# A change to a kernel

A Trainium2 kernel in Tile for eight cores. Each change is traced through the code before it is run; then its result is given, and at the end why.

## The inputs

From the reference program:

~~~python
D_MODEL = 1024
BATCH = 1
SEQ = 512
DEPTH = 1
MOBA_HEADS = 8
MOBA_HEAD_DIM = 64
MOBA_BLOCK = 256
MOBA_TOPK = 3
MOBA_QCHUNK = 64
SWA_Q_HEADS = 8
SWA_KV_HEADS = 2
SWA_HEAD_DIM = 64
SWA_WINDOW = 128
SWA_BLOCK = 128
MEM_HEADS = 4
MEM_HEAD_DIM = 128
MEM_LEN = 256
NUM_BUCKETS = 32
MAX_EXACT = NUM_BUCKETS // 2
REL_MAX_DISTANCE = 128
N_SELF_HEADS = MOBA_HEADS + SWA_Q_HEADS
FFN_HIDDEN = 2816
CONV_WIDTH = 3
RMS_EPS = 1e-6
MOBA_W = MOBA_HEADS * MOBA_HEAD_DIM
SWA_QW = SWA_Q_HEADS * SWA_HEAD_DIM
SWA_KVW = SWA_KV_HEADS * SWA_HEAD_DIM
MEM_W = MEM_HEADS * MEM_HEAD_DIM
IN_SPLITS = (MOBA_W, MOBA_W, MOBA_W, SWA_QW, SWA_KVW, SWA_KVW, MEM_W, D_MODEL, D_MODEL, D_MODEL)
IN_WIDTH = 3 * MOBA_W + SWA_QW + 2 * SWA_KVW + MEM_W + 3 * D_MODEL
kernel_name = "hybrid_moba_swa_mem_convffn"
_drawn_inputs = setup_float32
def setup_float32(seed: int = 0) -> dict:
    key = jax.random.key(0)
    ks = jax.random.split(key, 20)
    L, D, F = DEPTH, D_MODEL, FFN_HIDDEN
    return {
        "x": _normal(ks[0], (BATCH, SEQ, D), 1.0),
        "mem": _normal(ks[1], (BATCH, MEM_LEN, D), 1.0),
        "norm_mix_pre": 1.0 + _normal(ks[2], (L, D), 0.05),
        "norm_mix_post": 1.0 + _normal(ks[3], (L, D), 0.05),
        "norm_ffn_pre": 1.0 + _normal(ks[4], (L, D), 0.05),
        "norm_ffn_post": 1.0 + _normal(ks[5], (L, D), 0.05),
        "norm_mem": 1.0 + _normal(ks[6], (L, D), 0.05),
        "w_in": _normal(ks[7], (L, D, IN_WIDTH), D ** -0.5),
        "rel_bias": _normal(ks[8], (NUM_BUCKETS, N_SELF_HEADS), 0.3),
        "swa_sinks": _normal(ks[9], (L, SWA_Q_HEADS), 1.0),
        "w_mem_kv": _normal(ks[10], (L, D, 2 * MEM_W), D ** -0.5),
        "w_branch_moba": _normal(ks[11], (L, MOBA_W, D), MOBA_W ** -0.5),
        "w_branch_swa": _normal(ks[12], (L, SWA_QW, D), SWA_QW ** -0.5),
        "w_branch_mem": _normal(ks[13], (L, MEM_W, D), MEM_W ** -0.5),
        "w_out": _normal(ks[14], (L, D, D), D ** -0.5),
        "w_ffn_up": _normal(ks[15], (L, D, 2 * F), D ** -0.5),
        "ffn_conv_w": _normal(ks[16], (L, CONV_WIDTH, 2 * F), CONV_WIDTH ** -0.5),
        "ffn_conv_b": _normal(ks[17], (L, 2 * F), 0.02),
        "w_ffn_down": _normal(ks[18], (L, F, D), F ** -0.5),
    }
def setup_float32(seed=0):
    import zlib
    import numpy as np
    out = dict(_drawn_inputs(seed))
    spreads = {}
    factors = {'ffn_conv_b': 3.461}
    for name, (base, spread) in spreads.items():
        noise = np.random.default_rng([zlib.crc32(name.encode()), seed]).standard_normal(out[name].shape)
        drawn = base * np.exp(spread * noise) if base else spread * noise
        out[name] = __import__('jax').numpy.asarray(drawn.astype(out[name].dtype))
    for name, factor in factors.items():
        out[name] = (out[name] * factor).astype(out[name].dtype)
    return out
def setup_inputs():
    return {k: jnp.asarray(v).astype(jnp.bfloat16) for k, v in setup_float32(0).items()}
~~~

## The kernel

This version passes the check below.

~~~python
import math
import ml_dtypes
import numpy as np
import concourse.bass as bass
from concourse import mybir
BF = mybir.dt.bfloat16
F32 = mybir.dt.float32
ACTF = mybir.ActivationFunctionType
ALU = mybir.AluOpType
AX = mybir.AxisListType
MASK = -1.0e30
EPS = 1e-6
def input_shard_spec():
    return {"x": (None, ("core_a", "core_b", "hbm"), None), "mem": (None, ("core_a", "core_b", "hbm"), None)}
def _bucket(n):
    n = max(n, 0)
    if n < 16:
        return n
    v = np.float32(np.log(np.float32(n) / np.float32(16)).astype(np.float32)) / np.float32(math.log(8.0)) * np.float32(16)
    return min(16 + int(v), 31)
def _onehots():
    oh = np.zeros((33, 1024), np.float32)
    for m in range(640):
        d = 511 - m
        oh[_bucket(d) if d >= 0 else 32, m] = 1.0
    for m in range(384):
        d = 255 - m
        oh[_bucket(d) if 0 <= d < 128 else 32, 640 + m] = 1.0
    return oh.astype(ml_dtypes.bfloat16)
def kernel(tc, ins, outs):
    nc = tc.nc
    out = outs[0]
    RG = [list(range(8))]
    from contextlib import ExitStack
    with ExitStack() as es:
        pool = es.enter_context(tc.sbuf_pool(name="sb", bufs=1))
        wk = es.enter_context(tc.sbuf_pool(name="wk", bufs=2))
        pmm = es.enter_context(tc.psum_pool(name="pmm", bufs=4))
        ptp = es.enter_context(tc.psum_pool(name="ptp", bufs=2))
        pac = es.enter_context(tc.psum_pool(name="pac", bufs=2))
        dpool = es.enter_context(tc.tile_pool(name="dr", bufs=1, space=bass.MemoryType.DRAM))
        sy = nc.sync
        eye = np.eye(128, dtype=np.float32)
        ident_d = nc.inline_tensor(np.concatenate([eye, eye[::-1]], 1).astype(ml_dtypes.bfloat16), name="ident_c")
        oh_d = nc.inline_tensor(_onehots(), name="onehot_c")
        win = ins["w_in"][0]
        def wslice(src, off, n):
            return src[:, bass.ds(off, n)].rearrange("(k p) c -> p k c", p=128)
        def gate(load, dep):
            tc.add_manual_dep(load.ins, dep.ins.name, mybir.DependencyInfo(mybir.DependencyClass.Sync, mybir.DependencyReason.DATA), reason="load order")
            return load
        class Ordered:
            def __init__(self, eng):
                self.eng = eng
            def __getattr__(self, name):
                f = getattr(self.eng, name)
                def call(*a, **k):
                    return tc.keep_in_program_order(f(*a, **k))
                return call
        te, ve, ac_ = Ordered(nc.tensor), nc.vector, nc.scalar
        sa = nc.scalar
        xm = pool.tile([96, 1024], BF, name="xm")
        sy.dma_start(out=xm[0:64, :], in_=ins["x"][0])
        sa.dma_start(out=xm[64:96, :], in_=ins["mem"][0])
        pid = sy.partition_id()
        ident = pool.tile([128, 256], BF, name="ident")
        sa.dma_start(out=ident[:], in_=ident_d[:, :])
        gr = pool.tile([40, 128], BF, name="gr")
        rb = pool.tile([33, 16], BF, name="rb")
        ve.memset(rb[:], MASK)
        epst = pool.tile([128, 1], F32, name="epst")
        ve.memset(epst[:], EPS)
        wz = pool.tile([128, 512], BF, name="wz")
        ve.memset(wz[:], 0.0)
        ones = pool.tile([128, 128], BF, name="ones")
        ve.memset(ones[:], 1.0)
        def preload(func, src):
            dm = wk.tile([128, 1], F32, name="dm", bufs=2)
            ac_.activation(dm[0:src.shape[0]], src, func, scale=0.0)
        preload(ACTF.Sqrt, epst[:])
        nc.gpsimd.dma_start(out=rb[0:32, :], in_=ins["rel_bias"][:, :])
        oh = pool.tile([33, 1024], BF, name="oh")
        nc.gpsimd.dma_start(out=oh[:], in_=oh_d[:, :])
        for i, nm in enumerate(["norm_mix_pre", "norm_mem"]):
            nc.gpsimd.dma_start(out=gr[8 * i:8 * i + 8, :], in_=ins[nm][0].rearrange("(k p) -> k p", p=128))
        def warm(lhsT, n):
            pw = pac.tile([128, 512], F32, name="acc")
            for _ in range(n):
                te.matmul(pw[0:lhsT.shape[1]], lhsT, wz[:], start=True, stop=True)
        warm(wz[:, 0:128], 7)
        jrev = ident[:, 128:256]
        ident = ident[:, 0:128]
        kvh = pid // 4
        mh = pid // 2
        wA = pool.tile([128, 8, 128], BF, name="wA")
        wB = pool.tile([128, 8, 128], BF, name="wB")
        wV = pool.tile([128, 8, 128], BF, name="wV")
        sy.dma_start(out=wA[:, :, 0:64], in_=wslice(win, pid * 64, 64))
        sy.dma_start(out=wA[:, :, 64:128], in_=wslice(win, pid * 64 + 1536, 64))
        sy.dma_start(out=wB[:, :, 0:64], in_=wslice(win, pid * 64 + 512, 64))
        sy.dma_start(out=wB[:, :, 64:128], in_=wslice(win, kvh * 64 + 2048, 64))
        Tsw = pool.tile([128, 257], BF, name="Tsw")
        hTs = [pool.tile([128, 4, 512], BF, name=f"hT{i}") for i in range(2)]
        mT = pool.tile([128, 8, 256], BF, name="mT")
        bo = pool.tile([128, 9, 3, 64], BF, name="bo")
        sg = pool.tile([128, 24, 64], BF, name="sg")
        h2 = pool.tile([128, 8, 8, 64], BF, name="h2")
        ac = [pool.tile([128, 8, 64], BF, name=f"ac{j}") for j in range(3)]
        og = pool.tile([64, 2, 8, 512], BF, name="og")
        cc = es.enter_context(tc.collective(replica_groups=RG, shared_outs=[t[:] for t in (*hTs, mT, bo, sg, h2, og, *ac)], sems=13))
        sems = list(cc.sems)
        gc = pool.tile([128, 40], F32, name="gc")
        pg = ptp.tile([128, 128], BF, name="tp")
        te.transpose(pg[:, 0:16], gr[0:16], ident[0:16, 0:16])
        ve.tensor_copy(gc[:, 0:16], pg[:, 0:16])
        def gcol(i):
            return gc[:, 8 * i:8 * i + 8]
        U = pool.tile([16, 1024], BF, name="U")
        for c in range(2):
            pu = pmm.tile([128, 512], F32, name="mm")
            te.matmul(pu[0:16, :], rb[:], oh[:, 512 * c:512 * c + 512], start=True, stop=True)
            if c == 0:
                ac_.copy(U[:, 512 * c:512 * c + 512], pu[0:16, :])
            else:
                ve.tensor_copy(U[:, 512 * c:512 * c + 512], pu[0:16, :])
        ud = dpool.tile([16, 1024], BF, name="ud")
        sa.dma_start(out=ud[:], in_=U[:])
        Tmb = pool.tile([128, 512], BF, name="Tmb")
        ssa = pool.tile([96, 1], F32, name="ssa")
        ssb = pool.tile([96, 1], F32, name="ssb")
        junk = pool.tile([96, 1024], BF, name="junk")
        ac_.activation(junk[:, 0:512], xm[:, 0:512], ACTF.Square, accum_out=ssa[:])
        ve.scalar_tensor_tensor(junk[:, 512:1024], xm[:, 512:1024], 1.0, xm[:, 512:1024], op0=ALU.mult, op1=ALU.mult, accum_out=ssb[:])
        ve.tensor_tensor(ssa[:], ssa[:], ssb[:], op=ALU.add)
        ssr = pool.tile([96, 1], F32, name="ssr")
        ac_.activation(ssr[:], ssa[:], ACTF.Sqrt, bias=epst[0:96], scale=1.0 / 1024)
        ve.reciprocal(ssa[:], ssr[:])
        dg0 = pool.tile([96, 96], BF, name="dg0")
        ve.tensor_scalar(dg0[:], ident[0:96, 0:96], ssa[:], None, op0=ALU.mult)
        preload(ACTF.Exp, ssr[:])
        ho = pool.tile([128, 8, 64], BF, name="ho")
        mo = pool.tile([128, 8, 32], BF, name="mo")
        pts = []
        hos = []
        for i in range(2):
            ps = ptp.tile([128, 4, 96], F32, name="tp")
            pts.append(ps)
            for k in range(4):
                kk = 4 * i + k
                te.matmul(ps[:, k], xm[:, 128 * kk:128 * kk + 128], dg0[:], start=True, stop=True)
            hos.append(ve.tensor_tensor(ho[:, 4 * i:4 * i + 4], ps[:, :, 0:64], gcol(0)[:, 4 * i:4 * i + 4].unsqueeze(2).to_broadcast([128, 4, 64]), op=ALU.mult))
            n = cc.remote_dma_broadcast_einops(hTs[i][:], ho[:, 4 * i:4 * i + 4], remote_sem=sems[9 + i], repeat="R p k f -> S p k (R f)")
            cc.wait_inc(sems[9 + i], n, acquire=[hTs[i][:]])
        for i in range(2):
            mv = ve.tensor_tensor(mo[:, 4 * i:4 * i + 4], pts[i][:, :, 64:96], gcol(1)[:, 4 * i:4 * i + 4].unsqueeze(2).to_broadcast([128, 4, 32]), op=ALU.mult)
        n = cc.remote_dma_broadcast_einops(mT[:], mo[:], remote_sem=sems[11], repeat="R p k f -> S p k (R f)")
        cc.wait_inc(sems[11], n, acquire=[mT[:]])
        gate(sy.dma_start(out=wV[:, :, 0:64], in_=wslice(win, pid * 64 + 1024, 64)), hos[1])
        sy.dma_start(out=wV[:, :, 64:128], in_=wslice(win, kvh * 64 + 2176, 64))
        us = ud[bass.ds(pid + 8, 1), 640:896]
        sy.dma_start(out=Tsw[:, 0:256], in_=bass.AP(us.tensor, us.offset, [[1, 128], [1, 256]]))
        sy.dma_start(out=Tsw[:, 256:257], in_=ins["swa_sinks"][0:1, bass.ds(pid, 1)].to_broadcast([128, 1]))
        um = ud[bass.ds(pid, 1), 0:512]
        sy.dma_start(out=Tmb[:], in_=bass.AP(um.tensor, um.offset, [[1, 128], [1, 512]]))
        wG = pool.tile([128, 8, 384], BF, name="wG")
        gate(sy.dma_start(out=wG[:], in_=wslice(win, pid * 384 + 2816, 384)), mv)
        wQm = pool.tile([128, 8, 128], BF, name="wQm")
        sy.dma_start(out=wQm[:], in_=wslice(win, mh * 128 + 2304, 128))
        wKm = pool.tile([128, 8, 128], BF, name="wKm")
        sy.dma_start(out=wKm[:], in_=wslice(ins["w_mem_kv"][0], mh * 128, 128))
        wVm = pool.tile([128, 8, 64], BF, name="wVm")
        sy.dma_start(out=wVm[:], in_=wslice(ins["w_mem_kv"][0], pid * 64 + 512, 64))
        for i, nm in enumerate(["norm_mix_post", "norm_ffn_pre", "norm_ffn_post"]):
            sy.dma_start(out=gr[16 + 8 * i:24 + 8 * i, :], in_=ins[nm][0].rearrange("(k p) -> k p", p=128))
        cr = pool.tile([4, 2, 352], BF, name="cr")
        JW = [128, 128, 96]
        for hv in range(2):
            o = pid * 352 + hv * 2816
            sy.dma_start(out=cr[0:3, hv], in_=ins["ffn_conv_w"][0][:, bass.ds(o, 352)])
            sy.dma_start(out=cr[3:4, hv], in_=ins["ffn_conv_b"][0:1, bass.ds(o, 352)])
        wbr = pool.tile([128, 3, 4, 1024], BF, name="wbr", tag="wbr")
        wo = pool.tile([128, 8, 1024], BF, name="wo", tag="wo")
        wu = pool.tile([128, 8, 2, 352], BF, name="wu")
        wdr = ins["w_ffn_down"][0].rearrange("(r c) d -> r c d", c=352)
        wd = [None, None, None]
        def l_wbr(b, nm, dep):
            for h in range(2):
                gate(sy.dma_start(out=wbr[:, b, 2 * h:2 * h + 2], in_=ins[nm][0].rearrange("(k p) c -> p k c", p=128)[:, 2 * h:2 * h + 2]), dep)
        def l_wo(kk, dep):
            gate(sy.dma_start(out=wo[:, 2 * kk:2 * kk + 2], in_=ins["w_out"][0].rearrange("(k p) c -> p k c", p=128)[:, 2 * kk:2 * kk + 2]), dep)
        def l_wu(hv, dep):
            gate(sy.dma_start(out=wu[:, :, hv], in_=wslice(ins["w_ffn_up"][0], pid * 352 + hv * 2816, 352)), dep)
        def l_wd(j, tag, rhs, dep):
            if wd[j] is None:
                wd[j] = pool.tile([128, 8, 1024], BF, name=f"wd{j}", tag=tag)
            for rh in rhs:
                gate(sy.dma_start(out=wd[j][0:JW[j], 2 * rh:2 * rh + 2], in_=wdr[2 * rh:2 * rh + 2, 128 * j:128 * j + JW[j], :].rearrange("r p d -> p r d")), dep)
        warm(ho[:, 0:2].rearrange("p k f -> p (k f)"), 4)
        px = ptp.tile([128, 8, 64], BF, name="tp")
        for k in range(8):
            te.transpose(px[:, k], xm[0:64, 128 * k:128 * k + 128], ident[0:64, 0:64])
        xoT = pool.tile([128, 8, 64], BF, name="xoT")
        ve.tensor_copy(xoT[:], px[:])
        def hT(k):
            return hTs[k // 4][:, k % 4, :]
        def hTt(k, t):
            return hTs[k // 4][:, k % 4, 128 * t:128 * t + 128]
        qT = pool.tile([128, 512], BF, name="qT")
        kT = pool.tile([128, 512], BF, name="kT")
        vv = pool.tile([128, 4, 128], BF, name="vv")
        pq = pmm.tile([128, 512], F32, name="mm")
        pk = pmm.tile([128, 512], F32, name="mm")
        for kh in range(2):
            for p, w in ((pq, wA), (pk, wB)):
                for k in range(4 * kh, 4 * kh + 4):
                    te.matmul(p[:], w[:, k], hT(k), start=(k == 0), stop=(k == 7))
        ac_.mul(qT[:], pq[:], 0.125)
        ve.tensor_copy(kT[:], pk[:])
        pv = pmm.tile([128, 4, 128], F32, name="mm")
        for t in range(4):
            for k in range(8):
                te.matmul(pv[:, t], hTt(k, t), wV[:, k], start=(k == 0), stop=(k == 7))
        ac_.copy(vv[:], pv[:])
        oT = pool.tile([64, 8, 3, 64], BF, name="oT")
        qm = pool.tile([128, 512], BF, name="qm")
        km = pool.tile([128, 256], BF, name="km")
        vm = pool.tile([128, 2, 64], BF, name="vm")
        sgs = pool.tile([128, 3, 512], BF, name="sgs")
        def st_a(b, i):
            ps = pmm.tile([128, 512], F32, name="mm")
            extra, scale = 0, 1.0
            if b == 1:
                lo = max(0, i - 1)
                w = 128 * (i - lo + 1)
                extra = 1
                te.matmul(ps[:, 0:w + 1], jrev, Tsw[:, 256 - w:257], start=True, stop=False)
                te.matmul(ps[:, 0:w], qT[64:128, 128 * i:128 * i + 128], kT[64:128, 128 * lo:128 * i + 128], start=False, stop=True)
            elif b == 0:
                w = 128 * (i + 1)
                te.matmul(ps[:, 0:w], jrev, Tmb[:, 512 - w:512], start=True, stop=False)
                te.matmul(ps[:, 0:w], qT[0:64, 128 * i:128 * i + 128], kT[0:64, 0:w], start=False, stop=True)
            else:
                w = 256
                scale = 1.0 / math.sqrt(128.0)
                te.matmul(ps[:, 0:256], qm[:, 128 * i:128 * i + 128], km[:], start=True, stop=True)
            nm = wk.tile([128, 1], F32, name="nm", bufs=6)
            ve.tensor_reduce(nm[:], ps[:, 0:w + extra], axis=AX.X, op=ALU.max, negate=True)
            if scale != 1.0:
                ve.tensor_scalar(nm[:], nm[:], scale, None, op0=ALU.mult)
            rsum = wk.tile([128, 1], F32, name="rsum", bufs=6)
            P = wk.tile([128, 513], BF, name="P", bufs=4)
            ex = ac_.activation(P[:, 0:w + extra], ps[:, 0:w + extra], ACTF.Exp, bias=nm[:], scale=scale, accum_out=rsum[:])
            return [b, i, w // 128, P, rsum, None, ex]
        def st_b(st, ev):
            b, i, nb, P, rsum, _, _ = st
            rinv = wk.tile([128, 1], F32, name="rinv", bufs=3)
            ve.reciprocal(rinv[:], rsum[:])
            dg = wk.tile([128, 128], BF, name="dg", bufs=2)
            ve.tensor_scalar(dg[:], ident, rinv[:], None, op0=ALU.mult)
            pt = ptp.tile([128, 4, 128], F32, name="tp")
            for j in range(nb):
                te.matmul(pt[:, j], P[:, 128 * j:128 * j + 128], dg[:], start=True, stop=True)
            PT = wk.tile([128, 4, 128], BF, name="PT", bufs=4)
            if ev:
                ac_.copy(PT[:, 0:nb], pt[:, 0:nb])
            else:
                ve.tensor_copy(PT[:, 0:nb], pt[:, 0:nb])
            st[5] = PT
        pos = {}
        def st_c(st):
            b, i, nb, _, _, PT, _ = st
            if i == 0:
                pos[b] = pac.tile([64, 512], F32, name="acc")
            po = pos[b]
            for j in range(nb):
                if b == 1:
                    v = vv[:, max(0, i - 1) + j, 64:128]
                elif b == 0:
                    v = vv[:, j, 0:64]
                else:
                    v = vm[:, j]
                te.matmul(po[:, 128 * i:128 * i + 128], v, PT[:, j], start=(j == 0), stop=(j == nb - 1))
            if i == 3:
                held["ev"] = ve.tensor_scalar(oT[:, :, b, :], po[:].rearrange("p (s f) -> p s f", s=8), 0.5, None, op0=ALU.mult)
                src = oT[:, :, b, :]
                n = 0
                for p0, s0 in ((0, 1), (64, 0)):
                    n += cc.remote_dma_broadcast_einops(bo[p0:p0 + 64, s0:s0 + 8, b, :], src, remote_sem=sems[b], rearrange="R p S f -> S p R f")
                cc.wait_inc(sems[b], n, acquire=[bo[:, :, b, :]])
        held = {}
        def f_mq(h):
            if h == 0:
                held["mq"] = pmm.tile([128, 512], F32, name="mm")
            pq = held["mq"]
            for k in range(4 * h, 4 * h + 4):
                te.matmul(pq[:], wQm[:, k], hT(k), start=(k == 0), stop=(k == 7))
            if h == 1:
                ac_.copy(qm[:], pq[:])
        def f_mk():
            pk = pmm.tile([128, 256], F32, name="mm")
            for k in range(8):
                te.matmul(pk[:], wKm[:, k], mT[:, k], start=(k == 0), stop=(k == 7))
            ve.tensor_copy(km[:], pk[:])
        def f_mv():
            pv = pmm.tile([128, 2, 64], F32, name="mm")
            for t in range(2):
                for k in range(8):
                    te.matmul(pv[:, t], mT[:, k, 128 * t:128 * t + 128], wVm[:, k], start=(k == 0), stop=(k == 7))
            ve.tensor_copy(vm[:], pv[:])
        def f_gate(b, h):
            if h == 0:
                held["g"] = pmm.tile([128, 512], F32, name="mm")
            p = held["g"]
            for k in range(4 * h, 4 * h + 4):
                te.matmul(p[:], wG[:, k, 128 * b:128 * b + 128], hT(k), start=(k == 0), stop=(k == 7))
            if h == 1:
                ac_.activation(sgs[:, b], p[:], ACTF.Tanh, scale=0.5)
        def f_gsend():
            n = 0
            for b in range(3):
                n += cc.remote_dma_broadcast_einops(sg[:].rearrange("p (r b) f -> p r b f", b=3)[:, :, b, :], sgs[:, b].rearrange("p (s f) -> p s f", s=8), remote_sem=sems[3], rearrange="R p S f -> S p R f")
            cc.wait_inc(sems[3], n, acquire=[sg[:]])
        cw = pool.tile([128, 24], F32, name="cw")
        def f_small():
            pg2 = ptp.tile([128, 128], BF, name="tp")
            te.transpose(pg2[:, 0:40], gr[0:40], ident[0:40, 0:40])
            ve.tensor_copy(gc[:, 16:40], pg2[:, 16:40])
            pg3 = ptp.tile([128, 32], BF, name="tp")
            for hv in range(2):
                for j in range(3):
                    c0 = hv * 12 + j * 4
                    te.transpose(pg3[0:JW[j], c0:c0 + 4], cr[:, hv, 128 * j:128 * j + JW[j]], ident[0:4, 0:4])
            pg3v = pg3[:, 0:24].rearrange("p (h j c) -> p h j c", h=2, j=3)
            cwv = cw[:].rearrange("p (h j c) -> p h j c", h=2, j=3)
            ve.tensor_copy(cwv[:, :, 0:2], pg3v[:, :, 0:2])
            ve.tensor_copy(cwv[0:96, :, 2], pg3v[0:96, :, 2])
        tmp = {}
        def branch(b):
            p = pmm.tile([128, 8, 64], F32, name="mm")
            for d in range(8):
                for j in range(4):
                    te.matmul(p[:, d], wbr[:, b, j, 128 * d:128 * d + 128], bo[:, 2 * j + 1, b, :], start=(j == 0), stop=(j == 3))
            t = wk.tile([128, 8, 64], F32, name="mgt", tag="tf", bufs=6)
            ve.scalar_tensor_tensor(t[:], sg[:, 8 * b:8 * b + 8, :], 1.0, p[:], op0=ALU.add, op1=ALU.mult)
            tmp[b] = t
        blocks = [(b, i) for b in (1, 0, 2) for i in range(4)]
        fill = {0: lambda: f_gate(1, 0), 1: lambda: f_gate(1, 1), 2: lambda: f_gate(0, 0), 3: lambda: f_gate(0, 1), 4: lambda: f_mq(0), 5: lambda: f_mq(1),
                6: f_mk, 7: f_mv, 8: lambda: f_gate(2, 0), 9: lambda: f_gate(2, 1), 10: f_gsend, 11: f_small}
        ldl = {0: lambda d: l_wbr(1, "w_branch_swa", d), 1: lambda d: l_wbr(0, "w_branch_moba", d), 3: lambda d: l_wbr(2, "w_branch_mem", d),
               5: lambda d: l_wo(0, d), 6: lambda d: l_wo(1, d), 7: lambda d: l_wo(2, d), 8: lambda d: l_wo(3, d)}
        sts = []
        for s in range(len(blocks) + 3):
            if s < len(blocks):
                sts.append(st_a(*blocks[s]))
                if s in ldl:
                    ldl[s](sts[s][6])
            if s in fill:
                fill[s]()
            if 0 <= s - 2 < len(blocks):
                st_b(sts[s - 2], s % 2)
            if s - 2 == len(blocks) - 1:
                preload(ACTF.Sqrt, sts[-1][5][:, 0, 0:1])
            if s >= 3:
                st_c(sts[s - 3])
                if s == 10:
                    l_wu(0, held["ev"])
        l_wu(1, held["ev"])
        l_wd(0, "wd0", range(4), held["ev"])
        branch(1)
        branch(0)
        t01 = wk.tile([128, 8, 64], F32, name="mgt", tag="tf", bufs=6)
        ve.tensor_tensor(t01[:], tmp[1][:], tmp[0][:], op=ALU.add)
        mg = pool.tile([128, 8, 64], BF, name="mg")
        py = pac.tile([128, 8, 64], F32, name="acc")
        for h in range(2):
            p = pmm.tile([128, 4, 64], F32, name="mm")
            for d in range(4):
                for j in range(4):
                    bm = te.matmul(p[:, d], wbr[:, 2, j, 512 * h + 128 * d:512 * h + 128 * d + 128], bo[:, 2 * j + 1, 2, :], start=(j == 0), stop=(j == 3))
            t = wk.tile([128, 4, 64], F32, name="mgu", tag="tu", bufs=2)
            ve.scalar_tensor_tensor(t[:], sg[:, 16 + 4 * h:20 + 4 * h, :], 1.0, p[:], op0=ALU.add, op1=ALU.mult)
            mgi = ve.tensor_tensor(mg[:, 4 * h:4 * h + 4], t01[:, 4 * h:4 * h + 4], t[:], op=ALU.add)
        for h in range(2):
            for d in range(8):
                for k in range(4 * h, 4 * h + 4):
                    wom = te.matmul(py[:, d], wo[:, k, 128 * d:128 * d + 128], mg[:, k], start=(h == 0 and d == 0 and k == 0), stop=(h == 1 and d == 7 and k == 7), skip_group_check=True)
        def rms_bcast(src):
            sq = wk.tile([128, 8, 64], BF, name="sq")
            ac_.activation(sq[:], src, ACTF.Square)
            pn = ptp.tile([128, 64], F32, name="tp")
            for k in range(8):
                te.matmul(pn[:], ones[:], sq[:, k], start=(k == 0), stop=(k == 7))
            r = wk.tile([128, 64], F32, name="rb_")
            ac_.activation(r[:], pn[:], ACTF.Sqrt, bias=epst[:], scale=1.0 / 1024)
            held["r"] = r
            rb16 = wk.tile([128, 64], BF, name="rc_")
            with nc.allow_low_precision(reason="bf16 row scale"):
                ve.reciprocal(rb16[:], r[:])
            return rb16[:].unsqueeze(1).to_broadcast([128, 8, 64])
        def gb(i):
            return gcol(i).unsqueeze(2).to_broadcast([128, 8, 64])
        pgm = wk.tile([128, 8, 64], BF, name="pgm")
        x1 = pool.tile([128, 8, 64], BF, name="x1")
        r = rms_bcast(py[:])
        ve.tensor_tensor(pgm[:], py[:], gb(2), op=ALU.mult)
        ve.tensor_tensor(pgm[:], pgm[:], r, op=ALU.mult)
        x1i = ve.tensor_tensor(x1[:], pgm[:], xoT[:], op=ALU.add)
        r = rms_bcast(x1[:])
        preload(ACTF.Gelu_apprx_tanh, held["r"][:, 0:1])
        hg = wk.tile([128, 8, 64], BF, name="pgm")
        ve.tensor_tensor(hg[:], x1[:], gb(3), op=ALU.mult)
        h2o = pool.tile([128, 8, 64], BF, name="h2o")
        hi = ve.tensor_tensor(h2o[:], hg[:], r, op=ALU.mult)
        n = cc.remote_dma_broadcast_einops(h2[:].rearrange("p r k f -> p r (k f)"), h2o[:].rearrange("p k f -> p (k f)"), remote_sem=sems[4], repeat="R p f -> S p R f")
        cc.wait_inc(sems[4], n, acquire=[h2[:]])
        l_wd(1, "wo", range(4), hi)
        l_wd(2, "wbr", range(4), hi)
        warm(h2o[:, 0:2].rearrange("p k f -> p (k f)"), 10)
        x1T = pool.tile([64, 1024], BF, name="x1T")
        for j in range(3):
            w = JW[j]
            ts = []
            for hv in range(2):
                p = pmm.tile([128, 512], F32, name="mm")
                for k in range(8):
                    te.matmul(p[0:w], wu[:, k, hv, 128 * j:128 * j + w], h2[:, :, k, :], start=(k == 0), stop=(k == 7))
                c0 = hv * 12 + j * 4
                t = wk.tile([128, 512], F32, name="cv", tag="tf", bufs=6)
                ac_.activation(t[0:w], p[0:w], ACTF.Identity, bias=cw[0:w, c0 + 3:c0 + 4], scale=cw[0:w, c0 + 2:c0 + 3])
                ve.scalar_tensor_tensor(t[0:w, 1:512], p[0:w, 0:511], cw[0:w, c0 + 1:c0 + 2], t[0:w, 1:512], op0=ALU.mult, op1=ALU.add)
                ve.scalar_tensor_tensor(t[0:w, 2:512], p[0:w, 0:510], cw[0:w, c0:c0 + 1], t[0:w, 2:512], op0=ALU.mult, op1=ALU.add)
                ts.append(t)
            g = wk.tile([128, 512], F32, name="gl", tag="tf", bufs=6)
            ac_.activation(g[0:w], ts[0][0:w], ACTF.Gelu_apprx_tanh)
            a = wk.tile([128, 512], BF, name="aa")
            ve.tensor_tensor(a[0:w], g[0:w], ts[1][0:w], op=ALU.mult)
            n = cc.remote_dma_broadcast_einops(ac[j][0:w], a[0:w].rearrange("p (s f) -> p s f", s=8), remote_sem=sems[5 + j], rearrange="R p S f -> S p R f")
            cc.wait_inc(sems[5 + j], n, acquire=[ac[j][:]])
        preload(ACTF.Sqrt, g[0:96, 0:1])
        p2 = pac.tile([128, 8, 64], F32, name="acc")
        for j in range(3):
            w = JW[j]
            if j == 2:
                pf = ptp.tile([64, 8, 128], BF, name="tp")
                for k in range(8):
                    te.transpose(pf[:, k], x1[:, k], ident)
                ac_.copy(x1T[:], pf[:].rearrange("p k f -> p (k f)"))
            for d in range(8):
                for R in range(8):
                    te.matmul(p2[:, d], wd[j][0:w, R, 128 * d:128 * d + 128], ac[j][0:w, R], start=(j == 0 and R == 0 and d == 0), stop=(j == 2 and R == 7 and d == 7), skip_group_check=True)
        sq = wk.tile([128, 8, 64], BF, name="sq")
        ac_.activation(sq[:], p2[:], ACTF.Square)
        yg = wk.tile([128, 8, 64], BF, name="pgm")
        ve.tensor_tensor(yg[:], p2[:], gb(4), op=ALU.mult)
        pn = pac.tile([64, 1], F32, name="acc")
        for k in range(8):
            te.matmul(pn[:], sq[:, k], ones[:, 0:1], start=(k == 0), stop=(k == 7))
        rt = pool.tile([64, 1], F32, name="rt")
        ac_.activation(rt[:], pn[:], ACTF.Sqrt, bias=epst[0:64], scale=1.0 / 1024)
        ve.reciprocal(rt[:], rt[:])
        fo = pool.tile([64, 2, 512], BF, name="fo")
        for h in range(2):
            pf = ptp.tile([64, 4, 128], BF, name="tp")
            for k in range(4):
                te.transpose(pf[:, k], yg[:, 4 * h + k], ident)
            ve.scalar_tensor_tensor(fo[:, h], pf[:].rearrange("p k f -> p (k f)"), rt[:], x1T[:, 512 * h:512 * h + 512], op0=ALU.mult, op1=ALU.add)
            n = cc.remote_dma_broadcast_einops(og[:, h], fo[:, h], remote_sem=sems[8 if h == 0 else 12], repeat="R p f -> S p R f")
            cc.wait_inc(sems[8 if h == 0 else 12], n, acquire=[og[:, h]])
            sy.dma_start(out=out[0].rearrange("(r p) (h d) -> p h r d", p=64, h=2)[:, h], in_=og[:, h])
~~~

## The check

Each version is built for the chip and then run in the instruction-level simulator with its race detector on. The run must end, and the outputs must be finite and agree with the reference within bounds. A version can fail by a data race, a semaphore race, a deadlock, NaN or inf, wrong values, a read of memory that it has not written, or a refusal by the build. The simulator fills memory that was never written with NaN and refuses most reads of bytes that still belong to an earlier tile. Tile gives a tile its slot at its first write; tiles of one tag take their slots in the order in which the code first writes them, while other ready work may be reordered; a deadlock over slots is found when the kernel is built.

## Change 1, to the kernel above

~~~diff
--- before.py
+++ after.py
@@ -3,6 +3,7 @@
 import numpy as np
 import concourse.bass as bass
 from concourse import mybir
+from concourse.libnrt import TRN2_NUM_CORES_PER_NODE, PhysicalAddress, get_dma_mask_from_physical, logical_to_physical_core_id
 BF = mybir.dt.bfloat16
 F32 = mybir.dt.float32
 ACTF = mybir.ActivationFunctionType
@@ -78,16 +79,16 @@
             dm = wk.tile([128, 1], F32, name="dm", bufs=2)
             ac_.activation(dm[0:src.shape[0]], src, func, scale=0.0)
         preload(ACTF.Sqrt, epst[:])
+        for i, nm in enumerate(["norm_mix_pre", "norm_mem"]):
+            nc.gpsimd.dma_start(out=gr[8 * i:8 * i + 8, :], in_=ins[nm][0].rearrange("(k p) -> k p", p=128))
         nc.gpsimd.dma_start(out=rb[0:32, :], in_=ins["rel_bias"][:, :])
         oh = pool.tile([33, 1024], BF, name="oh")
         nc.gpsimd.dma_start(out=oh[:], in_=oh_d[:, :])
-        for i, nm in enumerate(["norm_mix_pre", "norm_mem"]):
-            nc.gpsimd.dma_start(out=gr[8 * i:8 * i + 8, :], in_=ins[nm][0].rearrange("(k p) -> k p", p=128))
         def warm(lhsT, n):
             pw = pac.tile([128, 512], F32, name="acc")
             for _ in range(n):
                 te.matmul(pw[0:lhsT.shape[1]], lhsT, wz[:], start=True, stop=True)
-        warm(wz[:, 0:128], 7)
+        warm(wz[:, 0:128], 9)
         jrev = ident[:, 128:256]
         ident = ident[:, 0:128]
         kvh = pid // 4
@@ -104,10 +105,10 @@
         mT = pool.tile([128, 8, 256], BF, name="mT")
         bo = pool.tile([128, 9, 3, 64], BF, name="bo")
         sg = pool.tile([128, 24, 64], BF, name="sg")
-        h2 = pool.tile([128, 8, 8, 64], BF, name="h2")
+        h2 = [pool.tile([128, 8, 4, 64], BF, name=f"h2{i}") for i in range(2)]
         ac = [pool.tile([128, 8, 64], BF, name=f"ac{j}") for j in range(3)]
         og = pool.tile([64, 2, 8, 512], BF, name="og")
-        cc = es.enter_context(tc.collective(replica_groups=RG, shared_outs=[t[:] for t in (*hTs, mT, bo, sg, h2, og, *ac)], sems=13))
+        cc = es.enter_context(tc.collective(replica_groups=RG, shared_outs=[t[:] for t in (*hTs, mT, bo, sg, *h2, og, *ac)], sems=14))
         sems = list(cc.sems)
         gc = pool.tile([128, 40], F32, name="gc")
         pg = ptp.tile([128, 128], BF, name="tp")
@@ -115,17 +116,6 @@
         ve.tensor_copy(gc[:, 0:16], pg[:, 0:16])
         def gcol(i):
             return gc[:, 8 * i:8 * i + 8]
-        U = pool.tile([16, 1024], BF, name="U")
-        for c in range(2):
-            pu = pmm.tile([128, 512], F32, name="mm")
-            te.matmul(pu[0:16, :], rb[:], oh[:, 512 * c:512 * c + 512], start=True, stop=True)
-            if c == 0:
-                ac_.copy(U[:, 512 * c:512 * c + 512], pu[0:16, :])
-            else:
-                ve.tensor_copy(U[:, 512 * c:512 * c + 512], pu[0:16, :])
-        ud = dpool.tile([16, 1024], BF, name="ud")
-        sa.dma_start(out=ud[:], in_=U[:])
-        Tmb = pool.tile([128, 512], BF, name="Tmb")
         ssa = pool.tile([96, 1], F32, name="ssa")
         ssb = pool.tile([96, 1], F32, name="ssb")
         junk = pool.tile([96, 1024], BF, name="junk")
@@ -155,6 +145,18 @@
             mv = ve.tensor_tensor(mo[:, 4 * i:4 * i + 4], pts[i][:, :, 64:96], gcol(1)[:, 4 * i:4 * i + 4].unsqueeze(2).to_broadcast([128, 4, 32]), op=ALU.mult)
         n = cc.remote_dma_broadcast_einops(mT[:], mo[:], remote_sem=sems[11], repeat="R p k f -> S p k (R f)")
         cc.wait_inc(sems[11], n, acquire=[mT[:]])
+        warm(wz[:, 0:128], 3)
+        U = pool.tile([16, 1024], BF, name="U")
+        for c in range(2):
+            pu = pmm.tile([128, 512], F32, name="mm")
+            te.matmul(pu[0:16, :], rb[:], oh[:, 512 * c:512 * c + 512], start=True, stop=True)
+            if c == 0:
+                ac_.copy(U[:, 512 * c:512 * c + 512], pu[0:16, :])
+            else:
+                ve.tensor_copy(U[:, 512 * c:512 * c + 512], pu[0:16, :])
+        ud = dpool.tile([16, 1024], BF, name="ud")
+        sa.dma_start(out=ud[:], in_=U[:])
+        Tmb = pool.tile([128, 512], BF, name="Tmb")
         gate(sy.dma_start(out=wV[:, :, 0:64], in_=wslice(win, pid * 64 + 1024, 64)), hos[1])
         sy.dma_start(out=wV[:, :, 64:128], in_=wslice(win, kvh * 64 + 2176, 64))
         us = ud[bass.ds(pid + 8, 1), 640:896]
@@ -195,7 +197,7 @@
                 wd[j] = pool.tile([128, 8, 1024], BF, name=f"wd{j}", tag=tag)
             for rh in rhs:
                 gate(sy.dma_start(out=wd[j][0:JW[j], 2 * rh:2 * rh + 2], in_=wdr[2 * rh:2 * rh + 2, 128 * j:128 * j + JW[j], :].rearrange("r p d -> p r d")), dep)
-        warm(ho[:, 0:2].rearrange("p k f -> p (k f)"), 4)
+        warm(wz[:, 0:128], 7)
         px = ptp.tile([128, 8, 64], BF, name="tp")
         for k in range(8):
             te.transpose(px[:, k], xm[0:64, 128 * k:128 * k + 128], ident[0:64, 0:64])
@@ -345,7 +347,7 @@
             tmp[b] = t
         blocks = [(b, i) for b in (1, 0, 2) for i in range(4)]
         fill = {0: lambda: f_gate(1, 0), 1: lambda: f_gate(1, 1), 2: lambda: f_gate(0, 0), 3: lambda: f_gate(0, 1), 4: lambda: f_mq(0), 5: lambda: f_mq(1),
-                6: f_mk, 7: f_mv, 8: lambda: f_gate(2, 0), 9: lambda: f_gate(2, 1), 10: f_gsend, 11: f_small}
+                6: f_mk, 7: f_mv, 8: lambda: f_gate(2, 0), 9: lambda: f_gate(2, 1), 10: f_gsend, 11: f_small, 12: lambda: branch(1)}
         ldl = {0: lambda d: l_wbr(1, "w_branch_swa", d), 1: lambda d: l_wbr(0, "w_branch_moba", d), 3: lambda d: l_wbr(2, "w_branch_mem", d),
                5: lambda d: l_wo(0, d), 6: lambda d: l_wo(1, d), 7: lambda d: l_wo(2, d), 8: lambda d: l_wo(3, d)}
         sts = []
@@ -366,8 +368,8 @@
                     l_wu(0, held["ev"])
         l_wu(1, held["ev"])
         l_wd(0, "wd0", range(4), held["ev"])
-        branch(1)
         branch(0)
+        warm(wz[:, 0:128], 3)
         t01 = wk.tile([128, 8, 64], F32, name="mgt", tag="tf", bufs=6)
         ve.tensor_tensor(t01[:], tmp[1][:], tmp[0][:], op=ALU.add)
         mg = pool.tile([128, 8, 64], BF, name="mg")
@@ -405,25 +407,30 @@
         ve.tensor_tensor(pgm[:], py[:], gb(2), op=ALU.mult)
         ve.tensor_tensor(pgm[:], pgm[:], r, op=ALU.mult)
         x1i = ve.tensor_tensor(x1[:], pgm[:], xoT[:], op=ALU.add)
+        warm(wz[:, 0:128], 7)
         r = rms_bcast(x1[:])
         preload(ACTF.Gelu_apprx_tanh, held["r"][:, 0:1])
         hg = wk.tile([128, 8, 64], BF, name="pgm")
         ve.tensor_tensor(hg[:], x1[:], gb(3), op=ALU.mult)
         h2o = pool.tile([128, 8, 64], BF, name="h2o")
-        hi = ve.tensor_tensor(h2o[:], hg[:], r, op=ALU.mult)
-        n = cc.remote_dma_broadcast_einops(h2[:].rearrange("p r k f -> p r (k f)"), h2o[:].rearrange("p k f -> p (k f)"), remote_sem=sems[4], repeat="R p f -> S p R f")
-        cc.wait_inc(sems[4], n, acquire=[h2[:]])
+        for i in range(2):
+            hi = ve.tensor_tensor(h2o[:, 4 * i:4 * i + 4], hg[:, 4 * i:4 * i + 4], r[:, 0:4], op=ALU.mult)
+            sm = sems[4 if i == 0 else 13]
+            n = cc.remote_dma_broadcast_einops(h2[i][:].rearrange("p r k f -> p r (k f)"), h2o[:, 4 * i:4 * i + 4].rearrange("p k f -> p (k f)"), remote_sem=sm, repeat="R p f -> S p R f")
+            cc.wait_inc(sm, n, acquire=[h2[i][:]])
         l_wd(1, "wo", range(4), hi)
         l_wd(2, "wbr", range(4), hi)
-        warm(h2o[:, 0:2].rearrange("p k f -> p (k f)"), 10)
+        warm(wz[:, 0:128], 12)
         x1T = pool.tile([64, 1024], BF, name="x1T")
         for j in range(3):
             w = JW[j]
             ts = []
+            pu = [pmm.tile([128, 512], F32, name="mm") for _ in range(2)]
+            for kh, hv in ([(0, 0), (0, 1), (1, 0), (1, 1)] if j == 0 else [(0, 0), (1, 0), (0, 1), (1, 1)]):
+                for k in range(4 * kh, 4 * kh + 4):
+                    te.matmul(pu[hv][0:w], wu[:, k, hv, 128 * j:128 * j + w], h2[kh][:, :, k - 4 * kh, :], start=(k == 0), stop=(k == 7))
             for hv in range(2):
-                p = pmm.tile([128, 512], F32, name="mm")
-                for k in range(8):
-                    te.matmul(p[0:w], wu[:, k, hv, 128 * j:128 * j + w], h2[:, :, k, :], start=(k == 0), stop=(k == 7))
+                p = pu[hv]
                 c0 = hv * 12 + j * 4
                 t = wk.tile([128, 512], F32, name="cv", tag="tf", bufs=6)
                 ac_.activation(t[0:w], p[0:w], ACTF.Identity, bias=cw[0:w, c0 + 3:c0 + 4], scale=cw[0:w, c0 + 2:c0 + 3])
@@ -464,6 +471,17 @@
             for k in range(4):
                 te.transpose(pf[:, k], yg[:, 4 * h + k], ident)
             ve.scalar_tensor_tensor(fo[:, h], pf[:].rearrange("p k f -> p (k f)"), rt[:], x1T[:, 512 * h:512 * h + 512], op0=ALU.mult, op1=ALU.add)
-            n = cc.remote_dma_broadcast_einops(og[:, h], fo[:, h], remote_sem=sems[8 if h == 0 else 12], repeat="R p f -> S p R f")
-            cc.wait_inc(sems[8 if h == 0 else 12], n, acquire=[og[:, h]])
-            sy.dma_start(out=out[0].rearrange("(r p) (h d) -> p h r d", p=64, h=2)[:, h], in_=og[:, h])
+        for arm in tc.SwitchCoreId([mybir.EngineType.Pool], n=TRN2_NUM_CORES_PER_NODE):
+            rank = arm.logical % 8
+            dst = logical_to_physical_core_id(arm.logical - rank, arm.node_id_4, trn_type="TRN2")
+            pa = PhysicalAddress.from_phys(dst)
+            mask = get_dma_mask_from_physical(arm.pa.phys, dst)
+            for h in range(2):
+                cc.remote_dma(og[:, h, rank, :], fo[:, h], remote_sem=sems[8 if h == 0 else 12], pid=pa.pnc, routing_id=pa.rid, dma_engine_mask=mask)
+            if rank == 0:
+                for h in range(2):
+                    n = sum(bin(get_dma_mask_from_physical(logical_to_physical_core_id(arm.logical + q, arm.node_id_4, trn_type="TRN2"), dst)).count("1") for q in range(8))
+                    cc.wait_inc(sems[8 if h == 0 else 12], n, acquire=[og[:, h]])
+        with tc.If(pid == 0):
+            for h in range(2):
+                sy.dma_start(out=out[0].rearrange("(r p) (h d) -> p h r d", p=64, h=2)[:, h], in_=og[:, h])
~~~

### Trace

1. Hunks in order.
 - An import from libnrt.
 - The two `gr` loads move ahead of `rb` and `oh` on the gpsimd queue.
 - The first `warm` goes from 7 to 9.
 - `h2` becomes two tiles [128,8,4,64], and `sems` goes from 13 to 14.
 - The `U`/`ud`/`Tmb` block moves after the `mT` send, with a `warm` of 3 before it.
 - The `warm` on `ho` becomes 7 on `wz`.
 - `branch(1)` moves into `fill` at s=12; a `warm` of 3 follows `branch(0)`.
 - A `warm` of 7 follows `x1`; `h2o` is built and sent in halves; the `warm` on `h2o` becomes 12 on `wz`.
 - The up-projection takes two `mm` tiles with a new loop order.
 - The final gather goes to rank 0 through `SwitchCoreId`, and only `pid == 0` stores `out`.

2. Early loads. `te.transpose(pg[:, 0:16], gr[0:16], ...)` reads rows 0..15. These are written by the same two loads, 8 rows each, now issued earlier. `rb` gets its memset, then rows 0..31 from the DMA. Row 32 keeps MASK. The matmul `rb[:], oh[...]` still follows all writers in the code, so its dependencies are recorded.

3. Moved `U` block. Could a use precede it? `us = ud[bass.ds(pid + 8, 1), 640:896]` and `um` stand below the new place, and `Tmb` is first filled after it. `U` is written in two halves of 512 columns, stored to `ud`, and then read. The old consumers between the two places, `ssa`, `dg0`, `ho` and `mo` among them, do not name `U`, `ud` or `Tmb`. The two `pu` tiles are tag `mm`, while the `pts` tiles are tag `tp`. The moved matmuls therefore need no slot that `pts` holds. `pts` uses both `tp` slots, the first after `pg` is copied out. `px` takes `pts[0]`'s slot once its `ho` and `mo` reads finish, and neither read waits on a later TensorE instruction.

4. Warm tiles on tag `acc`, two slots. In order of first write: warm9, warm3, warm7, pos[1], pos[0], pos[2], warm3, `py`, warm7, warm12, `p2`, `pn`.
 - The second warm3 takes the slot of pos[0], evacuated at s=10.
 - `py` takes that of pos[2], evacuated by the `ve.tensor_scalar` at s=14.
 - warm7 takes warm3's slot, so a live `py` is not disturbed.
 - warm12 takes `py`'s slot. `py`'s last reads are the Square and the first `pgm` multiply. Both lie upstream of `x1`, and neither needs warm12.
 - `p2` takes warm7's slot and `pn` takes warm12's.
 Each predecessor is released by work that stands earlier, so no slot cycle appears. `wz` is memset whole, [128,512]; `wz[:, 0:128]` as stationary gives 128 output rows by 512 fp32 columns, exactly one bank.

5. `branch(1)` at s=12. Does its data exist? `wbr[:, 1]` is loaded at s=0. `bo[:, :, 1]` is sent at s=6 (block 3, i=3), with its `wait_inc` on sems[1]. `sg` is sent by `f_gsend` at s=10, after `f_gate(2, 1)` at s=9 has written the third `sgs` part. So `tmp[1]`'s operands are acquired before s=12.

 Could TensorE, held in program order, block across cores? Its matmuls wait for every core's s=6 send. That send needs TensorE only up to s=6 on each core, so the wait points backward. The Vector op waits for `sg`, sent from work of s≤9 on each peer, again backward. The `mm` tile comes after the st_a tile of s=11, and four slots suffice. Tag `tf` then holds `tmp[1]`, `tmp[0]` and `t01`, three of six. `t01` reads `tmp[1]` and `tmp[0]`, both set. The reuse of `wbr` by `wd[2]` still comes after the last `branch` reads.

6. `h2` halves. `r` is [128,8,64] broadcast over axis 1, so `r[:, 0:4]` is the same row scale for both halves. For i=0, `h2o[:, 0:4]` goes to `h2[0]` on sems[4]; for i=1, `h2o[:, 4:8]` goes to `h2[1]` on sems[13]. Each semaphore has one sender set and one wait, and index 13 is inside 14. Per partition a source is 4*64 = 256 elements, and `h2[i]` viewed as p r (k f) is 8 by 256, so the shapes agree. Both tiles appear in `shared_outs` through `*h2`.

7. Up-projection. The order for j=0 is (kh,hv) = (0,0),(0,1),(1,0),(1,1); for j=1 and 2 it is (0,0),(1,0),(0,1),(1,1).
 - At kh=0, k runs 0..3 with start at k=0.
 - At kh=1, k runs 4..7 with index 0..3 into `h2[1]` and stop at k=7.
 For j=0 two groups are open at once. The Trainium skill's PSUM page says a `first_mm` clears bits over its whole bank and quadrants. Here `pu[0]` and `pu[1]` are separate `mm` tiles of 2 KiB each, so neither clears the other. w is 128, 128, 96, within `wu`'s 352 columns. `p = pu[hv]` then feeds the unchanged convolution. Two tiles per j against four slots leaves j+1 room.

8. Final gather. An arm sends `fo[:, h]`, 64 by 512, to `og[:, h, rank, :]` on the group's rank 0. Eight ranks thus fill both halves at disjoint indices. Do the counts match? The sender uses mask(arm.pa.phys, dst). The receiver sums popcounts of mask(physical of logical+q, dst) for q=0..7, and rank 0's `arm.logical` is the group base. The two formulas name the same eight pairs. The DMA page says each participating engine's last descriptor posts one increment after its data, and the popcount sum fits that. h=0 uses sems[8] and h=1 uses sems[12], so one half cannot satisfy the other's wait.

9. Do the stores order after the wait? `cc.wait_inc(..., acquire=[og[:, h]])` is inside the Pool switch, and `sy.dma_start(... in_=og[:, h])` is a later read of the same tile inside `tc.If(pid == 0)`. Tile tracks that dependency from the tile's access history. The switch's treatment of arms without a wait is not printed. The arms of ranks 1..7 hold no `wait_inc` on sems[8] or [12], and no sender targets them there, so likely nothing is left hanging. `og` there is neither written nor read.

10. Is `out` complete? Core 0 writes all 512 rows and both 512-column halves. Cores 1..7 now write nothing. Whether the check reads their copies is not printed. If it does, NaN would appear there. The new helper names and `pid == 0` as a runtime condition are also unseen builder matters.

11. Forecast: the printed dependencies, slots, indices and counts close. The riskiest new access is the store of `og` on core 0, closed by the rank-0 `wait_inc` with `acquire=[og[:, h]]` and its matching popcount sum. The residual risk is the single-core output and the switch's handling in the build. A pass is expected.

Verdict before the run: it passes the check (chance of passing: 70 in 100).

### Result

The version passed the check.

## Why change 1 passed

A near version read memory that it had not written, or went out of bounds:

~~~text
concourse.bass_interp.WorkerFailure: Worker process crashed during simulation: 2 (exit code 1), 3 (exit code 1), 4 (exit code 1), 5 (exit code 1), 6 (exit code 1), 7 (exit code 1)
Worker 2 raised RuntimeError: Attempt to read data for sbuf tensor og_162 (id: 29) accessed memory that's uninitialized
(The other workers' errors are in this exception's `raised`, and on stderr.)
~~~

From that version to this one:

~~~diff
--- before.py
+++ after.py
@@ -483,4 +483,5 @@
                     n = sum(bin(get_dma_mask_from_physical(logical_to_physical_core_id(arm.logical + q, arm.node_id_4, trn_type="TRN2"), dst)).count("1") for q in range(8))
                     cc.wait_inc(sems[8 if h == 0 else 12], n, acquire=[og[:, h]])
-        for h in range(2):
-            sy.dma_start(out=out[0].rearrange("(r p) (h d) -> p h r d", p=64, h=2)[:, h], in_=og[:, h])
+        with tc.If(pid == 0):
+            for h in range(2):
+                sy.dma_start(out=out[0].rearrange("(r p) (h d) -> p h r d", p=64, h=2)[:, h], in_=og[:, h])
~~~

The easiest place to break was the final store. Change 1 replaces the broadcast of `fo` into every core's `og` with `cc.remote_dma(og[:, h, rank, :], fo[:, h], ...)` addressed only to `dst`, the group's rank 0. Core 0 receives eight slices per half; cores 1 to 7 receive nothing and no other line writes their `og`. `with tc.If(pid == 0):` confines `sy.dma_start(... in_=og[:, h])` to the core that was filled.

The near version differs only by that guard. Its store ran on every core, and its message is "Attempt to read data for sbuf tensor og_162" that is uninitialized, on worker 2; six workers crashed. The missing wait did not stop them: a dependent after the arms join waits for the largest announced total, and the join pads the arms that announced less, so the read goes ahead over NaN-filled memory. The rule is the simulator's, stated by the message and the check. In the kernel before change 1, `repeat="R p f -> S p R f"` pushed all slices to every core, which protected the same unguarded store there.

On core 0 the order rests on `acquire=[og[:, h]]`, with the popcount sum over the eight senders' masks as its count and a separate semaphore per half.

On a chip. No chip run of this version is shown, and a pass in the simulator leaves that open.

The trace in hindsight. Steps 8 to 10 decided it: eight slices reach rank 0's `og`, the store on core 0 follows the wait, and "`og` there is neither written nor read" on the others. Step 9 credits access history, but `acquire=` makes the store wait for the count.

Step 3 is false in "the first after `pg` is copied out": `pg` holds one of two `tp` slots, `pts[0]` takes the other, and it is `pts[1]` that needs `pg`'s slot. No consequence follows; `px` after `pts[0]` recounts correctly.

Steps 9 and 10 left open the arms without a wait, the helper names, and the unwritten outputs of cores 1 to 7. The pass settles that the build accepts them and that those outputs do not fail this check.

To carry over. When a broadcast into every core's buffer becomes a send to one core, list every later read of that buffer and check that it runs only on the core that receives the data, after a wait whose count sums all senders.
